# A change to a kernel

A Trainium2 kernel in Tile for eight cores. Each change is traced through the code before it is run; then its result is given, and at the end why.

## The inputs

From the reference program:

~~~python
D_MODEL = 1024
BATCH = 1
SEQ = 256
DEPTH = 2
HEAD_DIM = 64
RWKV_HEADS = (D_MODEL // 2) // HEAD_DIM
FOX_HEADS = (D_MODEL // 2) // HEAD_DIM
RWKV_WIDTH = RWKV_HEADS * HEAD_DIM
FOX_WIDTH = FOX_HEADS * HEAD_DIM
MIX_WIDTH = RWKV_WIDTH + FOX_WIDTH
DECAY_LORA = int(max(32, round(1.8 * RWKV_WIDTH ** 0.5 / 32) * 32))
AAA_LORA = int(max(32, round(1.8 * RWKV_WIDTH ** 0.5 / 32) * 32))
GATE_LORA = int(max(32, round(0.6 * RWKV_WIDTH ** 0.8 / 32) * 32))
RWKV_COLS = 3 * RWKV_WIDTH + DECAY_LORA + AAA_LORA + GATE_LORA
FOX_COLS = 3 * FOX_WIDTH + FOX_HEADS
IN_COLS = RWKV_COLS + FOX_COLS
FOX_BLOCK = 128
CONV_WIDTH = 31
D_FF = 2816
N_EXPERTS = 8
TOP_K = 2
D_FF_EXPERT = 3584
LN_EPS = 1e-5
GN_EPS = 64e-5
DEEPNORM_ALPHA = (2.0 * DEPTH) ** 0.25
DEEPNORM_BETA = (8.0 * DEPTH) ** -0.25
N_EVEN = (DEPTH + 1) // 2
N_ODD = DEPTH // 2
kernel_name = "hybrid_rwkv7_fox_conformer_moe_deepnorm"
~~~

The reference program's inputs, by name, type and shape, before any split over the cores:

~~~text
x: bfloat16 [1, 256, 1024]
mix_w_in: bfloat16 [1, 1024, 3240]
rwkv_mu: bfloat16 [1, 1696]
rwkv_w0: bfloat16 [1, 512]
rwkv_w_up: bfloat16 [1, 32, 512]
rwkv_a0: bfloat16 [1, 512]
rwkv_a_up: bfloat16 [1, 32, 512]
rwkv_g_up: bfloat16 [1, 96, 512]
rwkv_k_k: bfloat16 [1, 8, 64]
rwkv_k_a: bfloat16 [1, 8, 64]
rwkv_r_k: bfloat16 [1, 8, 64]
rwkv_gn_g: bfloat16 [1, 8, 64]
rwkv_gn_b: bfloat16 [1, 8, 64]
fox_b_f: bfloat16 [1, 8]
mix_w_out: bfloat16 [1, 1024, 1024]
mix_ln_g: bfloat16 [1, 1024]
mix_ln_b: bfloat16 [1, 1024]
ffn_w_gate: bfloat16 [1, 1024, 2816]
ffn_w_up: bfloat16 [1, 1024, 2816]
ffn_w_down: bfloat16 [1, 2816, 1024]
ffn_ln_g: bfloat16 [1, 1024]
ffn_ln_b: bfloat16 [1, 1024]
conv_w_pw1: bfloat16 [1, 1024, 2048]
conv_b_pw1: bfloat16 [1, 2048]
conv_w_dw: bfloat16 [1, 31, 1024]
conv_b_dw: bfloat16 [1, 1024]
conv_ln_g: bfloat16 [1, 1024]
conv_ln_b: bfloat16 [1, 1024]
conv_w_pw2: bfloat16 [1, 1024, 1024]
conv_b_pw2: bfloat16 [1, 1024]
conv_post_ln_g: bfloat16 [1, 1024]
conv_post_ln_b: bfloat16 [1, 1024]
moe_w_router: bfloat16 [1, 1024, 8]
moe_w_gate: bfloat16 [1, 8, 1024, 3584]
moe_w_up: bfloat16 [1, 8, 1024, 3584]
moe_w_down: bfloat16 [1, 8, 3584, 1024]
moe_ln_g: bfloat16 [1, 1024]
moe_ln_b: bfloat16 [1, 1024]
~~~

## The kernel

This version passes the check below. Parts that the changes do not touch are left out, as marked.

~~~python
import math
import numpy as np
import concourse.bass as bass
from concourse import mybir
F32 = mybir.dt.float32
BF16 = mybir.dt.bfloat16
F32R = mybir.dt.float32r
U32 = mybir.dt.uint32
ACT = mybir.ActivationFunctionType
ALU = mybir.AluOpType
AX = mybir.AxisListType
ALPHA = 4.0 ** 0.25
LN_EPS = 1e-5
GN_EPS = 64e-5
KAPPA = -math.exp(-0.5)
NB = 7
FFB = 512
def input_shard_spec():
    ax = ("core_a", "core_b", "hbm")
    return {
        "rwkv_w0": (None, ax),
        "rwkv_w_up": (None, None, ax),
        "rwkv_a0": (None, ax),
        "rwkv_a_up": (None, None, ax),
        "rwkv_g_up": (None, None, ax),
        "rwkv_k_k": (None, ax, None),
        "rwkv_k_a": (None, ax, None),
        "rwkv_r_k": (None, ax, None),
        "rwkv_gn_g": (None, ax, None),
        "rwkv_gn_b": (None, ax, None),
        "fox_b_f": (None, ax),
        "ffn_w_gate": (None, None, ax),
        "ffn_w_up": (None, None, ax),
        "ffn_w_down": (None, ax, None),
        "conv_w_dw": (None, None, ax),
        "conv_b_dw": (None, ax),
        "moe_w_gate": (None, ax, None, None),
        "moe_w_up": (None, ax, None, None),
        "moe_w_down": (None, ax, None, None),
    }
def _tables():
    i = np.arange(128)
    s, t = i[:, None], i[None, :]
    up = (s < t)
    upi = (s <= t)
    def within(b):
        return (s // b) == (t // b)
    u16 = up & within(16)
    off = [up & within(2 * b) & ~within(b) for b in (16, 32, 64)]
    ident = np.eye(128)
    masks = [ident, up, upi]
    for m in [u16] + off:
        masks += [m, m.T]
    sel = np.zeros((128, 64))
    for r in range(8):
        for p in range(16):
            for h in range(2):
                sel[16 * r + p, 32 * h + 16 * h + p] = 1.0
    neg = np.where(t > s, -1e30, 0.0)
    ones_up = up.astype(np.float64)
    qe = np.zeros((128, 128))
    for j in range(4):
        qe[j, 32 * j:32 * j + 32] = 1.0
    tb = np.concatenate([m.astype(np.float64) for m in masks] + [sel, neg, ones_up, np.ones((128, 128)), qe], axis=1)
    quarter = np.where((s % 32) == (t % 32), 0.25, 0.0)
    iota = np.tile(np.arange(256)[None, :], (128, 1))
    tf = np.concatenate([ident, np.ones((128, 128)), quarter, iota], axis=1).astype(np.float32)
    return tb, tf
def kernel(tc, ins, outs):
    import ml_dtypes
    nc = tc.nc
    out = outs[0]
    tb_np, tf_np = _tables()
    tb_d = nc.inline_tensor(tb_np.astype(ml_dtypes.bfloat16), name="tabb")
    tf_d = nc.inline_tensor(tf_np, name="tabf")
    NTB = tb_np.shape[1]
    NTF = tf_np.shape[1]
    pid_s = nc.sync.partition_id()
    pid_a = nc.scalar.partition_id()
    pid_g = nc.gpsimd.partition_id()
    I = {k: v for k, v in ins.items()}
    big_cm = tc.sbuf_pool(name="big", bufs=1)
    big = big_cm.__enter__()
    ps_cm = tc.psum_pool(name="ps", bufs=8)
    psp = ps_cm.__enter__()
    cnt = [0]
    def ps(dt=F32):
        cnt[0] += 1
        n = 512 if dt == F32 else 1024
        return psp.tile([128, n], dt, name="ps%d" % cnt[0], tag="ps")
    BLK = 8192
    class Region:
        def __init__(self, base, size):
            self.base, self.size, self.cur = base, size, 0
        def tile(self, shape, dt, name):
            nb = int(np.prod(shape[1:])) * (4 if dt in (F32, U32, F32R) else 2)
            nb = (nb + 31) // 32 * 32
            assert self.cur + nb <= self.size, (name, self.cur, nb, self.size)
            t = big.tile(list(shape), dt, name=name, offset=self.base + self.cur)
            self.cur += nb
            return t
        def reset(self, at=0):
            self.cur = at
    MW = 18 * BLK
    misc = Region(MW, 206 * 1024 - MW)
    regE = Region(5 * BLK, 8 * BLK)
    regC = Region(13 * BLK, 5 * BLK)
    PT = misc.tile
    TB = PT([128, NTB], BF16, "TB")
    TF = PT([128, NTF], F32, "TF")
    o = 0
    mk = {}
    TBO = {}
    for nme in ("ident", "up", "upi", "u16", "u16L", "o16", "o16L", "o32", "o32L", "o64", "o64L"):
        mk[nme] = TB[:, o:o + 128]
        TBO[nme] = o
        o += 128
    sel = [TB[:, o:o + 32], TB[:, o + 32:o + 64]]
    o += 64
    mk["neg"] = TB[:, o:o + 128]
    mk["cup"] = TB[:, o + 128:o + 256]
    onesb = TB[:, o + 256:o + 384]
    qe = TB[0:4, o + 384:o + 512]
    identb = mk["ident"]
    identf, onesf, quarter, iota = TF[:, 0:128], TF[:, 128:256], TF[:, 256:384], TF[:, 384:640]
    X3 = PT([128, 2, 1024], BF16, "X3")
    regZ = Region(misc.base + misc.cur, 28 * 512)
    misc.cur += 28 * 512
    ZT = regZ.tile
    D2 = [None, None]
    D2[1] = PT([128, 2, 1024], BF16, "D2b")
    d1 = [ZT([32, 8, 128], BF16, "d1a"), PT([32, 8, 128], BF16, "d1b")]
    pp = PT([128, 2, 1024], BF16, "pp")
    yall = PT([128, 2, 128], BF16, "yall")
    x_own = ZT([32, 1024], BF16, "x_own")
    lnq = PT([128, 9, 256], BF16, "lnq")
    pcol = PT([128, 60], BF16, "pcol")
# ... lines 138 to 146 left out
    wA = regE.tile([128, 8, 545], BF16, "wA")
    xs = regE.tile([128, 2, 1024], BF16, "xs")
    xT = regE.tile([128, 8, 256], BF16, "xT")
    w_out = regE.tile([128, 8, 1024], BF16, "w_out")
    fg = regE.tile([128, 8, 352], BF16, "fg")
    fu = regE.tile([128, 8, 352], BF16, "fu")
    fd = regE.tile([128, 3, 1024], BF16, "fd")
    X1 = regE.tile([128, 2, 1024], BF16, "X1")
    x1T = regE.tile([128, 8, 256], BF16, "x1T")
    D2[0] = misc.tile([128, 2, 1024], BF16, "D2a")
    RT = regC.tile
# ... lines 158 to 160 left out
    x_d = I["x"]
    win = I["mix_w_in"]
    mu_d = I["rwkv_mu"]
    def col(c, p0, n, src, eng=None, w=1):
        (eng or nc.gpsimd).dma_start(out=pcol[p0:p0 + n, c:c + w], in_=src)
    def colv(src1d):
        return src1d.unsqueeze(1)
    def wseg(dst, src):
        nc.sync.dma_start(out=wA[:, :, dst[0]:dst[1]], in_=src.rearrange("(c p) f -> p c f", p=128))
    iot8 = PT([128, 8], F32, "iot8")
    nc.gpsimd.iota(iot8[:], [[1, 8]], base=0, channel_multiplier=0, allow_small_or_imprecise_dtypes=True)
    mhalf = PT([128, 1], F32, "mhalf")
    nc.vector.memset(pcol[:], 0.0)
    nc.vector.memset(mhalf[:], -0.5)
    onesr = RT([64, 256], F32, "onesr")
    nc.vector.memset(onesr[:], 1.0)
    nc.scalar.dma_start(out=TB[:, 0:128], in_=tb_d[:, 0:128])
    for h in range(2):
        nc.sync.dma_start(out=xs[:, h, :], in_=x_d[0, h * 128:(h + 1) * 128, :])
    wseg((192, 352), win[0, :, 1536:1696])
    wseg((128, 192), win[0, :, bass.ds(pid_s * 64 + 1024, 64)])
    wseg((0, 64), win[0, :, bass.ds(pid_s * 64 + 512, 64)])
    wseg((64, 128), win[0, :, bass.ds(pid_s * 64, 64)])
    col(1, 64, 64, colv(mu_d[0, 1536:1600]))
    col(1, 0, 64, colv(mu_d[0, bass.ds(pid_g * 64 + 1024, 64)]))
    nc.gpsimd.dma_start(out=w_up[64:96, :], in_=I["rwkv_w_up"][0])
    nc.gpsimd.dma_start(out=w_up[96:128, :], in_=I["rwkv_a_up"][0])
    col(0, 0, 64, colv(mu_d[0, bass.ds(pid_g * 64 + 512, 64)]))
    col(0, 64, 64, colv(mu_d[0, bass.ds(pid_g * 64, 64)]))
    col(2, 0, 96, colv(mu_d[0, 1600:1696]))
    nc.gpsimd.dma_start(out=g_up[:], in_=I["rwkv_g_up"][0])
    col(26, 0, 1, colv(I["fox_b_f"][0, :]), nc.scalar)
    nc.scalar.dma_start(out=wA[:, :, 544:545], in_=win[0, :, bass.ds(pid_a + 3232, 1)].rearrange("(c p) f -> p c f", p=128))
    col(3, 0, 64, colv(I["rwkv_w0"][0, :]), nc.scalar)
    col(4, 0, 64, colv(I["rwkv_a0"][0, :]), nc.scalar)
# ... lines 196 to 210 left out
    for h in range(2):
        nc.sync.dma_start(out=x_own[16 * h:16 * h + 16, :], in_=x_d[0, bass.ds(pid_s * 16 + 128 * h, 16), :])
    nc.sync.dma_start(out=fg[:], in_=I["ffn_w_gate"][0].rearrange("(c p) f -> p c f", p=128))
    nc.sync.dma_start(out=fu[:], in_=I["ffn_w_up"][0].rearrange("(c p) f -> p c f", p=128))
    nc.sync.dma_start(out=fd[:, 0:2, :], in_=I["ffn_w_down"][0, 0:256, :].rearrange("(c p) f -> p c f", p=128))
    nc.sync.dma_start(out=fd[0:96, 2, :], in_=I["ffn_w_down"][0, 256:352, :])
    names = ["mix_ln_g", "mix_ln_b", "ffn_ln_g", "ffn_ln_b", "conv_b_pw2", "conv_post_ln_g", "conv_post_ln_b", "moe_ln_g", "moe_ln_b"]
    for n, nm in enumerate(names):
        nc.sync.dma_start(out=lnq[:, n, :], in_=I[nm][0].rearrange("(j f) -> j f", j=4).unsqueeze(1).broadcast_to([4, 32, 256]))
    col2 = PT([128, 60], BF16, "pcol2")
    pc2 = PT([128, 60], F32, "pc2")
    nc.vector.memset(col2[:], 0.0)
    nc.sync.dma_start(out=col2[:, 0:1], in_=colv(I["conv_b_pw1"][0, bass.ds(pid_s * 128, 128)]))
    nc.sync.dma_start(out=col2[:, 1:2], in_=colv(I["conv_b_pw1"][0, bass.ds(pid_s * 128 + 1024, 128)]))
    nc.sync.dma_start(out=col2[:, 2:10], in_=I["conv_ln_g"][0].rearrange("(c p) -> p c", p=128))
    nc.sync.dma_start(out=col2[:, 10:18], in_=I["conv_ln_b"][0].rearrange("(c p) -> p c", p=128))
    nc.sync.dma_start(out=col2[:, 18:49], in_=I["conv_w_dw"][0].rearrange("j c -> c j"))
    bdw = PT([1, 128], BF16, "bdw")
    nc.sync.dma_start(out=bdw[:], in_=I["conv_b_dw"][:, :])
    nc.sync.dma_start(out=wr[:], in_=I["moe_w_router"][0].rearrange("(c p) e -> p c e", p=128))
    eid = PT([128, 1], F32, "eid")
    nc.sync.dma_start(out=eid[:], in_=iot8[:, bass.ds(pid_s, 1)])
    gblk, ublk, dblk = [], [], []
    wgd = I["moe_w_gate"][0, 0].rearrange("(c p) f -> p c f", p=128)
    wud = I["moe_w_up"][0, 0].rearrange("(c p) f -> p c f", p=128)
    wdd = I["moe_w_down"][0, 0].rearrange("(c p) f -> p c f", p=128)
    def gate(d, g):
        if g is not None:
            tc.add_manual_dep(d.ins, g.ins.name, mybir.DependencyInfo(mybir.DependencyClass.Sync, mybir.DependencyReason.DATA), reason="pace")
    def load_blk(i, g=None):
        t = big.tile([128, 8, 512], BF16, name="blk%d" % i, offset=(i % 18) * BLK)
        if i < 14:
            b = i // 2
            src = (wgd if i % 2 == 0 else wud)[:, :, b * FFB:(b + 1) * FFB]
            (gblk if i % 2 == 0 else ublk).append(t)
            gate(nc.sync.dma_start(out=t[:], in_=src), g)
        else:
            b = i - 14
            dblk.append(t)
            gate(nc.sync.dma_start(out=t[:].rearrange("p a b -> p (a b)").rearrange("p (c f) -> p c f", c=4), in_=wdd[:, 4 * b:4 * b + 4, :]), g)
    for i in range(3):
        load_blk(i)
    cc_cm = tc.collective(
        replica_groups=[list(range(8))],
        shared_outs=[d1[0][:], X1[:], D2[0][:], d1[1][:], X3[:], D2[1][:]], sems=8)
    mm = nc.tensor.matmul
    tr = nc.tensor.transpose
    def transpose_x(src, dst, dve=False):
        for hc in range(2):
            for h in range(2):
                pt = ps(BF16)
                for c in range(4):
                    cc_ = hc * 4 + c
                    g_ = tr(pt[:, c * 128:(c + 1) * 128], src[:, h, cc_ * 128:(cc_ + 1) * 128], identb)
                o_ = dst[:, hc * 4:hc * 4 + 4, h * 128:(h + 1) * 128]
                i_ = pt[:, 0:512].rearrange("p (c t) -> p c t", c=4)
                if h == 0 or dve:
                    nc.vector.tensor_copy(o_, i_)
                else:
                    nc.scalar.copy(o_, i_)
        return g_
# ... lines 272 to 275 left out
    transpose_x(xs, xT, dve=True)
    def proj(c0, n, pout, po=0):
        for c in range(8):
            mm(pout[po:po + n, 0:256], wA[:, c, c0:c0 + n], xT[:, c, :], start=(c == 0), stop=(c == 7))
# ... lines 280 to 284 left out
    nc.vector.tensor_scalar(hw[0:64, 3:4], pc[0:64, 6:7], -0.5, 1.0, ALU.mult, ALU.add)
    def shift(pg, n, ci, dst):
        nc.scalar.activation(dst[0:n, :], pg[0:n, 0:256], ACT.Identity, scale=omu[0:n, ci:ci + 1])
        return nc.vector.scalar_tensor_tensor(dst[0:n, 1:256], pg[0:n, 0:255], pc[0:n, ci:ci + 1], dst[0:n, 1:256], ALU.mult, ALU.add)
# ... lines 289 to 329 left out
    KH = KAPPA * 0.5
# ... lines 331 to 367 left out
    KR = RT([64, 2, 2, 128], F32R, "KR")
    def c2(ap):
        return ap.rearrange("p (c t) -> p c t", c=2)
    Bn = RT([64, 256], F32R, "Bn")
# ... lines 372 to 382 left out
    for i in range(2):
        mm(pM[i][:, 128:256], KR[:, i, 0, :], Bn[:, ch[i]], start=True, stop=True)
        mm(pM[i][:, 0:128], Bn[:, ch[i]], KR[:, i, 0, :], start=True, stop=True)
    def two(ap):
        return ap.rearrange("p (a t) -> p a t", a=2)
    ML = [[None] * 4 for _ in range(2)]
    LO = [[None] * 3 for _ in range(2)]
# ... lines 390 to 395 left out
    PP = [[RT3([128, 2, 128], F32R, "PP%d_%d" % (i, l)) for l in range(2)] for i in range(2)]
    WV = [ML[0][0], ML[1][0]]
# ... lines 398 to 405 left out
    for i in range(2):
        nc.gpsimd.tensor_tensor(PP[i][0][:], ML[i][0][:], identf.unsqueeze(1).broadcast_to([128, 2, 128]), ALU.add)
    def ev(i, o_, i_):
        if i == 0:
            nc.vector.tensor_copy(o_, i_)
        else:
            nc.scalar.copy(o_, i_)
    cur = [0, 0]
    def diag2(p):
        return p[:].rearrange("p (a t) -> p a t", a=4)[:, 0:4:3, :]
    def addP(i, lA, rA, lB, rB, last=False):
        pq = ps()
        old, new = PP[i][cur[i]], PP[i][1 - cur[i]]
# ... lines 419 to 426 left out
        src = pq[:, 0:128] if last else diag2(pq)
        d = new[:, 0, :] if last else new[:]
        o_ = old[:, 0, :] if last else old[:]
# ... lines 430 to 434 left out
    def upd(i, ml):
        old = PP[i][cur[i]]
        addP(i, ml[:, 1, :], fl(old[:]), old[:, 0, :], fl(ml[:]))
    def sqr(i, lv):
        o_ = ML[i][lv]
        pm = ps()
        mm(pm[:, 0:256], o_[:, 1, :], fl(o_[:]), start=True, stop=True)
        mm(pm[:, 256:512], o_[:, 0, :], fl(o_[:]), start=True, stop=True)
        ev(i, ML[i][lv + 1][:], diag2(pm))
    def mW(i, l):
        old = PP[i][cur[i]]
        pm = ps()
        mm(pm[:, 0:256], LO[i][l][:, 1, :], fl(old[:]), start=True, stop=True)
        mm(pm[:, 256:512], LO[i][l][:, 0, :], fl(old[:]), start=True, stop=True)
        ev(i, WV[i][:], diag2(pm))
    def mP(i, l):
        old = PP[i][cur[i]]
        addP(i, old[:, 1, :], fl(WV[i][:]), old[:, 0, :], fl(WV[i][:]), last=(l == 2))
    fxs = [None, None]
    def fox1(h):
# ... lines 455 to 463 left out
        Pe = regE.tile([128, 256], BF16, "Pe%d" % h)
# ... lines 465 to 467 left out
    def fox2(h):
        n, fs, Pe = fxs[h]
        pT = ps(BF16)
        for kb in range(h + 1):
            tr(pT[:, 128 * kb:128 * kb + 128], Pe[:, 128 * kb:128 * kb + 128], identb)
        PeT = regE.tile([128, 256], BF16, "PeT%d" % h)
        nc.vector.tensor_copy(PeT[:, 0:n], pT[:, 0:n])
        fxs[h] = (n, fs, PeT)
    def fox3(h):
        n, fs, PeT = fxs[h]
        pO = ps()
        for kb in range(h + 1):
            mm(pO[:, 0:64], PeT[:, 128 * kb:128 * kb + 128], vf[:, kb, :], start=(kb == 0), stop=(kb == h))
        nc.vector.tensor_scalar(yall[:, h, 64:128], pO[:, 0:64], fs[:, 2:3], None, ALU.mult)
    msch = tc.manual_schedule(engines={mybir.EngineType.PE})
# ... lines 483 to 516 left out
    VBK = RT3([128, 4, 64], F32R, "VBK")
# ... lines 518 to 549 left out
    U = RT3([128, 2, 64], F32R, "U")
# ... lines 551 to 585 left out
        py = ps()
# ... lines 587 to 593 left out
        pw_i = nc.gpsimd.tensor_tensor(st6[:, i, 7:8], st6[:, i, 7:8], mhalf[:], ALU.pow)
# ... lines 595 to 598 left out
    S_ = cc.sems
    def exchange(k, dst, src, **kw):
        inc = cc.remote_dma_broadcast_einops(dst, src, remote_sem=S_[k], **kw)
        cc.wait_inc(S_[k], inc, acquire=[dst])
# ... lines 603 to 607 left out
    row_g = [None]
    def row_to_T(src, name):
        pt = ps(BF16)
        for c in range(8):
            row_g[0] = tr(pt[:, 32 * c:32 * c + 32], src[:, 128 * c:128 * c + 128] if len(src.shape) == 2 else src[:, c, :], identb[0:32, 0:32])
        return pt
    def dense_q(lT, w):
        pz = ps()
        for j in range(4):
            for c in range(8):
                mm(pz[32 * j:32 * j + 32, 0:256], lT[:, 32 * c:32 * c + 32], w[:, c, 256 * j:256 * j + 256],
                   start=(c == 0), stop=(c == 7), tile_position=(0, 32 * j))
        return pz
    def ln_q(pz, gi, bi):
        nc.vector.tensor_tensor(zq[:], pz[:, 0:256], resid[:], ALU.add)
        nc.vector.bn_stats(sm[:, 0:6], zq[:])
        nc.vector.bn_aggr(sm[:, 6:8], sm[:, 0:6])
        nc.vector.scalar_tensor_tensor(sm[:, 7:8], sm[:, 6:7], sm[:, 6:7], sm[:, 7:8], ALU.mult, ALU.add)
        pst = ps()
        mm(pst[:, 0:2], quarter, sm[:, 6:8], start=True, stop=True)
        nc.vector.tensor_copy(sm[:, 8:10], pst[:, 0:2])
        nc.vector.tensor_tensor(sm[:, 10:11], sm[:, 8:9], sm[:, 8:9], ALU.mult)
        nc.vector.tensor_scalar(sm[:, 11:12], sm[:, 9:10], sm[:, 10:11], LN_EPS, ALU.subtract, ALU.add)
        nc.gpsimd.tensor_tensor(sm[:, 12:13], sm[:, 11:12], mhalf[:], ALU.pow)
        nc.vector.tensor_scalar(zq2[:], zq[:], sm[:, 8:9], sm[:, 12:13], ALU.subtract, ALU.mult)
        nc.vector.tensor_tensor(zq2[:], zq2[:], lnq[:, gi, :], ALU.mult)
        nc.vector.tensor_tensor(xq[:], zq2[:], lnq[:, bi, :], ALU.add)
    def to_rows():
        for half in range(2):
            pw_ = ps()
            for j2 in range(2):
                j = half * 2 + j2
                mm(pw_[0:32, 256 * j2:256 * j2 + 256], identb[:, 32 * j:32 * j + 32], xq[:], start=True, stop=True)
            if half == 0:
                nc.vector.tensor_copy(own32[:, 0:512], pw_[0:32, :])
            else:
                nc.scalar.copy(own32[:, 512:1024], pw_[0:32, :])
    def next_resid(bias=None):
        if bias is None:
            nc.scalar.mul(resid[:], xq[:], ALPHA)
        else:
            nc.vector.scalar_tensor_tensor(resid[:], xq[:], ALPHA, lnq[:, bias, :], ALU.mult, ALU.add)
    aT = PT([128, 256], BF16, "aT")
    pt = row_to_T(d1[0], "y")
    regC.reset()
    pw1 = RT([128, 8, 256], BF16, "pw1")
    X2 = RT([128, 2, 1024], BF16, "X2")
    x2T = RT([128, 8, 256], BF16, "x2T")
    diag = RT([128, 31, 128], BF16, "diag")
    hp = RT([128, 288], BF16, "hp")
    hc = RT([128, 2, 128], BF16, "hc")
    cn = RT([32, 1024], BF16, "cn")
    pw2 = RT([128, 8, 1024], BF16, "pw2")
    w1 = I["conv_w_pw1"]
    for a in range(2):
        gate(nc.sync.dma_start(out=pw1[:, :, 128 * a:128 * a + 128], in_=w1[0, :, bass.ds(pid_s * 128 + 1024 * a, 128)].rearrange("(c p) f -> p c f", p=128)), row_g[0])
    gate(nc.sync.dma_start(out=pw2[:], in_=I["conv_w_pw2"][0].rearrange("(c p) f -> p c f", p=128)), row_g[0])
    with tc.issue_after(pw_i.ins):
        nc.gpsimd.tensor_copy(pc2[:], col2[:])
        for j in range(31):
            nc.gpsimd.tensor_scalar(diag[:, j, :], identb, pc2[:, 18 + j:19 + j], None, ALU.mult)
    nc.vector.tensor_copy(aT[:], pt[:, 0:256])
    pz = dense_q(aT, w_out)
    ln_q(pz, 0, 1)
    to_rows()
    exchange(1, X1[:], own32[:], repeat="R (h p) f -> S (R p) h f", sizes={"h": 2})
    next_resid()
    g1_ = transpose_x(X1, x1T)
    for i in (3, 4, 5):
        load_blk(i, g1_)
    hT = regE.tile([128, 3, 256], BF16, "hTf")
    sg = regE.tile([128, 2, 256], F32, "sgf")
    fw = (128, 128, 96)
    for t in range(3):
        pgu = ps()
        n = fw[t]
        for a, w in enumerate((fg, fu)):
            for c in range(8):
                mm(pgu[0:n, 256 * a:256 * a + 256], w[:, c, 128 * t:128 * t + n], x1T[:, c, :], start=(c == 0), stop=(c == 7))
        nc.scalar.activation(sg[0:n, t % 2], pgu[0:n, 0:256], ACT.Silu)
        nc.vector.tensor_tensor(hT[0:n, t, :], sg[0:n, t % 2], pgu[0:n, 256:512], ALU.mult)
    for h in range(2):
# ... lines 690 to 699 left out
    def sum_q(D):
        pz = ps()
        for j in range(4):
            for h in range(2):
                row_g[0] = mm(pz[32 * j:32 * j + 32, 0:256], sel[h], D[:, h, 256 * j:256 * j + 256], start=(h == 0), stop=(h == 1), tile_position=(0, 32 * j))
        return pz
# ... lines 706 to 713 left out
    S_ = [None] * 3 + list(cc.sems)
# ... lines 715 to 741 left out
    nc.vector.bn_aggr(sm[0:32, 28:30], sm[0:32, 16:28])
    nc.vector.tensor_scalar(sm[0:32, 29:30], sm[0:32, 29:30], LN_EPS, None, ALU.add)
    nc.gpsimd.tensor_tensor(sm[0:32, 30:31], sm[0:32, 29:30], mhalf[0:32, :], ALU.pow)
    nc.vector.tensor_scalar(cn[:], dd, sm[0:32, 28:29], sm[0:32, 30:31], ALU.subtract, ALU.mult)
    pt = row_to_T(cn, "cn")
    for i in (12, 13, 14):
        load_blk(i, row_g[0])
    aT2 = PT([128, 256], BF16, "aT2")
    for c in range(8):
        nc.scalar.activation(aT2[:, 32 * c:32 * c + 32], pt[:, 32 * c:32 * c + 32], ACT.Silu, scale=pc2[:, 2 + c:3 + c], bias=pc2[:, 10 + c:11 + c])
    pz = dense_q(aT2, pw2)
    ln_q(pz, 5, 6)
    to_rows()
    exchange(5, X3[:], own32[:], repeat="R (h p) f -> S (R p) h f", sizes={"h": 2})
    next_resid()
    x3T = big.tile([128, 8, 256], BF16, name="x3T", offset=misc.base + misc.cur)
    misc.cur += 4096
    g5_ = transpose_x(X3, x3T)
    for i in range(15, 21):
        load_blk(i, g5_ if i < 18 else None)
    plg = ps()
    for h in range(2):
        for c in range(8):
            mm(plg[:, 8 * h:8 * h + 8], x3T[:, c, 128 * h:128 * h + 128], wr[:, c, :], start=(c == 0), stop=(c == 7))
    rt = PT([128, 2, 32], F32, "rt")
    ri = PT([128, 2, 8], U32, "ri")
    gm = PT([128, 2, 2], F32, "gm")
    for h in range(2):
        nc.vector.tensor_copy(rt[:, h, 0:8], plg[:, 8 * h:8 * h + 8])
        nc.vector.max(rt[:, h, 8:16], rt[:, h, 0:8])
        nc.vector.max_index(ri[:, h], rt[:, h, 8:16], rt[:, h, 0:8])
    for h in range(2):
        nc.vector.tensor_copy(rt[:, h, 16:18], ri[:, h, 0:2])
        nc.vector.tensor_scalar(rt[:, h, 18:20], rt[:, h, 16:18], eid[:, 0:1], None, ALU.is_equal)
        nc.vector.tensor_tensor(rt[:, h, 20:21], rt[:, h, 8:9], rt[:, h, 9:10], ALU.subtract)
        nc.scalar.activation(rt[:, h, 21:22], rt[:, h, 20:21], ACT.Tanh, scale=0.5)
        nc.vector.tensor_scalar(rt[:, h, 22:23], rt[:, h, 21:22], 0.5, 0.5, ALU.mult, ALU.add)
        nc.vector.tensor_scalar(rt[:, h, 23:24], rt[:, h, 21:22], -0.5, 0.5, ALU.mult, ALU.add)
        nc.vector.tensor_tensor(rt[:, h, 24:26], rt[:, h, 22:24], rt[:, h, 18:20], ALU.mult)
        nc.vector.tensor_tensor(gm[:, h, 0:1], rt[:, h, 18:19], rt[:, h, 19:20], ALU.add)
        nc.vector.tensor_tensor(gm[:, h, 1:2], rt[:, h, 24:25], rt[:, h, 25:26], ALU.add)
    gmb = PT([128, 2], BF16, "gmb")
    nc.vector.tensor_copy(gmb[:], gm[:, :, 0])
    ppos = ps()
    mm(ppos[:, 0:1], mk["cup"], gmb[:, 0:1], start=True, stop=True)
    mm(ppos[:, 1:2], mk["cup"], gmb[:, 1:2], start=True, stop=False)
    mm(ppos[:, 1:2], onesb, gmb[:, 0:1], start=False, stop=True)
    pos = PT([128, 2], F32, "pos")
    nc.vector.tensor_copy(pos[:], ppos[:, 0:2])
    pct = ps()
    mm(pct[0:1, 0:1], gmb[:, 0:1], onesb[:, 0:1], start=True, stop=False)
    mm(pct[0:1, 0:1], gmb[:, 1:2], onesb[:, 0:1], start=False, stop=True)
    cnti = PT([1, 1], mybir.dt.int32, "cnti")
    nc.vector.tensor_scalar(cnti[:], pct[0:1, 0:1], 1.0, None, ALU.max)
    SR = {}
    for e in (nc.tensor, nc.vector, nc.scalar):
        nreg = e.value_load(cnti[0:1, 0:1], min_val=1, max_val=256)
        SR[e] = e.shape_register(0)
        e.move_shape([SR[e]], [[(1, nreg)]])
    def dy(e, ap):
        return ap.shape_from_register(SR[e])
    Pd = PT([128, 2, 256], BF16, "Pd")
    Pg = PT([128, 2, 256], BF16, "Pg")
    for h in range(2):
        nc.vector.tensor_scalar(Pd[:, h, :], iota, pos[:, h:h + 1], gm[:, h, 0:1], ALU.is_equal, ALU.mult)
        nc.gpsimd.tensor_scalar(Pg[:, h, :], Pd[:, h, :], gm[:, h, 1:2], None, ALU.mult)
    xg = x3T
    for c in range(8):
        pgx = ps()
        for h in range(2):
            mm(dy(nc.tensor, pgx[:, 0:256]), X3[:, h, 128 * c:128 * c + 128], dy(nc.tensor, Pd[:, h, :]), start=(h == 0), stop=(h == 1))
        if c % 2 == 0:
            nc.vector.tensor_copy(dy(nc.vector, xg[:, c, :]), dy(nc.vector, pgx[:, 0:256]))
        else:
            nc.scalar.activation(dy(nc.scalar, xg[:, c, :]), dy(nc.scalar, pgx[:, 0:256]), ACT.Copy)
    PgT = PT([128, 2, 2, 128], BF16, "PgT")
    pgt = ps(BF16)
    for sb in range(2):
        for h in range(2):
            tr(pgt[:, (sb * 2 + h) * 128:(sb * 2 + h) * 128 + 128], Pg[:, h, 128 * sb:128 * sb + 128], identb)
    nc.vector.tensor_copy(PgT[:].rearrange("p a b c -> p (a b c)"), pgt[:, 0:512])
    regZ.reset()
    hm = ZT([128, 28, 256], BF16, "hm")
    sg2 = PT([128, 2, 256], BF16, "sg2")
    up2 = PT([128, 2, 256], BF16, "up2")
    nc.gpsimd.memset(sg2[:], 0.0)
    nc.gpsimd.memset(up2[:], 0.0)
    for t in range(28):
        pgu = ps()
        b, o0 = t // 4, (t % 4) * 128
        for a, w in enumerate((gblk[b], ublk[b])):
            for c in range(8):
                mm(dy(nc.tensor, pgu[:, 256 * a:256 * a + 256]), w[:, c, o0:o0 + 128], dy(nc.tensor, xg[:, c, :]), start=(c == 0), stop=(c == 7))
        nc.scalar.activation(dy(nc.scalar, sg2[:, t % 2]), dy(nc.scalar, pgu[:, 0:256]), ACT.Silu)
        nc.vector.tensor_copy(dy(nc.vector, up2[:, t % 2]), dy(nc.vector, pgu[:, 256:512]))
        nc.vector.tensor_tensor(hm[:, t, :], sg2[:, t % 2], up2[:, t % 2], ALU.mult)
    yT = PT([128, 8, 256], BF16, "yT") if False else x3T
    ysl = D2[0]
    ptr_ = [ps(BF16), ps(BF16)]
    yTt = [PT([128, 256], BF16, "yTt0"), PT([128, 256], BF16, "yTt1")]
    for y_ in yTt:
        nc.gpsimd.memset(y_[:], 0.0)
    for dd_ in range(8):
        py = ps()
        for t in range(28):
            wv = dblk[t // 4][:].rearrange("p a b -> p (a b)").rearrange("p (c f) -> p c f", c=4)
            mm(dy(nc.tensor, py[:, 0:256]), wv[:, t % 4, 128 * dd_:128 * dd_ + 128], dy(nc.tensor, hm[:, t, :]), start=(t == 0), stop=(t == 27))
        nc.vector.tensor_copy(dy(nc.vector, yTt[dd_ % 2][:]), dy(nc.vector, py[:, 0:256]))
        for sb in range(2):
            tr(ptr_[sb][:, 128 * dd_:128 * dd_ + 128], yTt[dd_ % 2][:, 128 * sb:128 * sb + 128], identb)
    ysb = PT([128, 2, 1024], BF16, "ysb") if False else X3
    nc.vector.tensor_copy(ysb[:, 0, :], ptr_[0][:])
    nc.scalar.copy(ysb[:, 1, :], ptr_[1][:])
    for h in range(2):
        for q in range(2):
            pd = ps()
            for sb in range(2):
                mm(pd[:], PgT[:, sb, h, :], ysb[:, sb, 512 * q:512 * q + 512], start=(sb == 0), stop=(sb == 1))
            if q == 0:
                nc.vector.tensor_copy(pp[:, h, 0:512], pd[:])
            else:
                nc.scalar.copy(pp[:, h, 512:1024], pd[:])
    exchange(6, D2[1][:], pp[:], rearrange="R (S p) h f -> S (R p) h f")
    pz = sum_q(D2[1])
    ln_q(pz, 7, 8)
    to_rows()
    exchange(7, D2[0][:], own32[:], repeat="R (h p) f -> S (R p) h f", sizes={"h": 2})
    nc.sync.dma_start(out=out[0].rearrange("(h q) f -> q h f", h=2), in_=D2[0][:])
    cc_cm.__exit__(None, None, None)
    ps_cm.__exit__(None, None, None)
    big_cm.__exit__(None, None, None)
~~~

## The check

Each version is built for the chip and then run in the instruction-level simulator with its race detector on. The run must end, and the outputs must be finite and agree with the reference within bounds. A version can fail by a data race, a semaphore race, a deadlock, NaN or inf, wrong values, a read of memory that it has not written, or a refusal by the build. The simulator fills memory that was never written with NaN and refuses most reads of bytes that still belong to an earlier tile. Tile gives a tile its slot at its first write; tiles of one tag take their slots in the order in which the code first writes them, while other ready work may be reordered; a deadlock over slots is found when the kernel is built. The race detector takes semaphore waits and drains, with what follows from them, as order. Queue order serves between TensorE's matmuls and transposes, except in the row-tile case below; on another engine it does not order a compute instruction's write after an earlier compute instruction's read, whatever the distance. It also counts as data races, when nothing orders them, two engines on one PSUM bank and 32-partition quadrant, reads included; two matmuls from different row tiles of one tiling mode into one bank and quadrant; and two Pool instructions in which different Q7 cores both read or both write the same 16 partitions, the cores being counted from each operand's start partition. A wait on an engine's compute instruction covers its earlier compute instructions. Most reads of SBUF or PSUM bytes last written under another tensor's name are refused, padding included.

## Change 1, to the kernel above

~~~diff
--- before.py
+++ after.py
@@ -34,9 +34,9 @@
         "ffn_w_down": (None, ax, None),
         "conv_w_dw": (None, None, ax),
         "conv_b_dw": (None, ax),
-        "moe_w_gate": (None, ax, None, None),
-        "moe_w_up": (None, ax, None, None),
-        "moe_w_down": (None, ax, None, None),
+        "moe_w_gate": (None, None, None, ax),
+        "moe_w_up": (None, None, None, ax),
+        "moe_w_down": (None, None, ax, None),
     }
 def _tables():
     i = np.arange(128)
@@ -63,8 +63,7 @@
         qe[j, 32 * j:32 * j + 32] = 1.0
     tb = np.concatenate([m.astype(np.float64) for m in masks] + [sel, neg, ones_up, np.ones((128, 128)), qe], axis=1)
     quarter = np.where((s % 32) == (t % 32), 0.25, 0.0)
-    iota = np.tile(np.arange(256)[None, :], (128, 1))
-    tf = np.concatenate([ident, np.ones((128, 128)), quarter, iota], axis=1).astype(np.float32)
+    tf = np.concatenate([ident, np.ones((128, 128)), quarter], axis=1).astype(np.float32)
     return tb, tf
 def kernel(tc, ins, outs):
     import ml_dtypes
@@ -93,7 +92,7 @@
         def __init__(self, base, size):
             self.base, self.size, self.cur = base, size, 0
         def tile(self, shape, dt, name):
-            nb = int(np.prod(shape[1:])) * (4 if dt in (F32, U32, F32R) else 2)
+            nb = int(np.prod(shape[1:])) * (2 if dt == BF16 else 4)
             nb = (nb + 31) // 32 * 32
             assert self.cur + nb <= self.size, (name, self.cur, nb, self.size)
             t = big.tile(list(shape), dt, name=name, offset=self.base + self.cur)
@@ -122,7 +121,7 @@
     onesb = TB[:, o + 256:o + 384]
     qe = TB[0:4, o + 384:o + 512]
     identb = mk["ident"]
-    identf, onesf, quarter, iota = TF[:, 0:128], TF[:, 128:256], TF[:, 256:384], TF[:, 384:640]
+    identf, onesf, quarter = TF[:, 0:128], TF[:, 128:256], TF[:, 256:384]
     X3 = PT([128, 2, 1024], BF16, "X3")
     regZ = Region(misc.base + misc.cur, 28 * 512)
     misc.cur += 28 * 512
@@ -170,6 +169,8 @@
     iot8 = PT([128, 8], F32, "iot8")
     nc.gpsimd.iota(iot8[:], [[1, 8]], base=0, channel_multiplier=0, allow_small_or_imprecise_dtypes=True)
     mhalf = PT([128, 1], F32, "mhalf")
+    iotab = PT([128, 256], BF16, "iotab")
+    nc.gpsimd.iota(iotab[:], [[1, 256]], base=0, channel_multiplier=0, allow_small_or_imprecise_dtypes=True)
     nc.vector.memset(pcol[:], 0.0)
     nc.vector.memset(mhalf[:], -0.5)
     onesr = RT([64, 256], F32, "onesr")
@@ -228,26 +229,27 @@
     bdw = PT([1, 128], BF16, "bdw")
     nc.sync.dma_start(out=bdw[:], in_=I["conv_b_dw"][:, :])
     nc.sync.dma_start(out=wr[:], in_=I["moe_w_router"][0].rearrange("(c p) e -> p c e", p=128))
-    eid = PT([128, 1], F32, "eid")
-    nc.sync.dma_start(out=eid[:], in_=iot8[:, bass.ds(pid_s, 1)])
-    gblk, ublk, dblk = [], [], []
-    wgd = I["moe_w_gate"][0, 0].rearrange("(c p) f -> p c f", p=128)
-    wud = I["moe_w_up"][0, 0].rearrange("(c p) f -> p c f", p=128)
-    wdd = I["moe_w_down"][0, 0].rearrange("(c p) f -> p c f", p=128)
     def gate(d, g):
         if g is not None:
             tc.add_manual_dep(d.ins, g.ins.name, mybir.DependencyInfo(mybir.DependencyClass.Sync, mybir.DependencyReason.DATA), reason="pace")
+    blk = {}
+    NSL = 15
     def load_blk(i, g=None):
-        t = big.tile([128, 8, 512], BF16, name="blk%d" % i, offset=(i % 18) * BLK)
-        if i < 14:
-            b = i // 2
-            src = (wgd if i % 2 == 0 else wud)[:, :, b * FFB:(b + 1) * FFB]
-            (gblk if i % 2 == 0 else ublk).append(t)
-            gate(nc.sync.dma_start(out=t[:], in_=src), g)
+        e, k = i // 3, i % 3
+        off = (i % NSL) * BLK
+        if k < 2:
+            if k == 0:
+                t = big.tile([128, 8, 896], BF16, name="blk%d" % i, offset=off)
+            else:
+                t = blk[i - 1]
+            src = I["moe_w_gate" if k == 0 else "moe_w_up"][0, e].rearrange("(c p) f -> p c f", p=128)
+            gate(nc.sync.dma_start(out=t[:, :, 448 * k:448 * k + 448], in_=src), g)
         else:
-            b = i - 14
-            dblk.append(t)
-            gate(nc.sync.dma_start(out=t[:].rearrange("p a b -> p (a b)").rearrange("p (c f) -> p c f", c=4), in_=wdd[:, 4 * b:4 * b + 4, :]), g)
+            t = big.tile([128, 4, 1024], BF16, name="blk%d" % i, offset=off)
+            wd_ = I["moe_w_down"][0, e]
+            gate(nc.sync.dma_start(out=t[:, 0:3, :], in_=wd_[64:448, :].rearrange("(c p) f -> p c f", p=128)), g)
+            gate(nc.sync.dma_start(out=t[:, 3, :], in_=wd_[0:128, :]), g)
+        blk[i] = t
     for i in range(3):
         load_blk(i)
     cc_cm = tc.collective(
@@ -653,19 +655,18 @@
     pw1 = RT([128, 8, 256], BF16, "pw1")
     X2 = RT([128, 2, 1024], BF16, "X2")
     x2T = RT([128, 8, 256], BF16, "x2T")
-    diag = RT([128, 31, 128], BF16, "diag")
     hp = RT([128, 288], BF16, "hp")
     hc = RT([128, 2, 128], BF16, "hc")
+    diag = RT([128, 31, 128], BF16, "diag")
     cn = RT([32, 1024], BF16, "cn")
     pw2 = RT([128, 8, 1024], BF16, "pw2")
     w1 = I["conv_w_pw1"]
     for a in range(2):
         gate(nc.sync.dma_start(out=pw1[:, :, 128 * a:128 * a + 128], in_=w1[0, :, bass.ds(pid_s * 128 + 1024 * a, 128)].rearrange("(c p) f -> p c f", p=128)), row_g[0])
     gate(nc.sync.dma_start(out=pw2[:], in_=I["conv_w_pw2"][0].rearrange("(c p) f -> p c f", p=128)), row_g[0])
-    with tc.issue_after(pw_i.ins):
-        nc.gpsimd.tensor_copy(pc2[:], col2[:])
-        for j in range(31):
-            nc.gpsimd.tensor_scalar(diag[:, j, :], identb, pc2[:, 18 + j:19 + j], None, ALU.mult)
+    nc.vector.tensor_copy(pc2[:], col2[:])
+    for j in range(31):
+        nc.scalar.activation(diag[:, j, :], identb, ACT.Copy, scale=pc2[:, 18 + j:19 + j])
     nc.vector.tensor_copy(aT[:], pt[:, 0:256])
     pz = dense_q(aT, w_out)
     ln_q(pz, 0, 1)
@@ -757,110 +758,189 @@
     x3T = big.tile([128, 8, 256], BF16, name="x3T", offset=misc.base + misc.cur)
     misc.cur += 4096
     g5_ = transpose_x(X3, x3T)
-    for i in range(15, 21):
-        load_blk(i, g5_ if i < 18 else None)
     plg = ps()
     for h in range(2):
         for c in range(8):
             mm(plg[:, 8 * h:8 * h + 8], x3T[:, c, 128 * h:128 * h + 128], wr[:, c, :], start=(c == 0), stop=(c == 7))
+    regS = Region(15 * BLK, 3 * BLK)
     rt = PT([128, 2, 32], F32, "rt")
     ri = PT([128, 2, 8], U32, "ri")
-    gm = PT([128, 2, 2], F32, "gm")
+    me = PT([128, 2, 4, 8], F32, "me")
     for h in range(2):
         nc.vector.tensor_copy(rt[:, h, 0:8], plg[:, 8 * h:8 * h + 8])
         nc.vector.max(rt[:, h, 8:16], rt[:, h, 0:8])
         nc.vector.max_index(ri[:, h], rt[:, h, 8:16], rt[:, h, 0:8])
-    for h in range(2):
-        nc.vector.tensor_copy(rt[:, h, 16:18], ri[:, h, 0:2])
-        nc.vector.tensor_scalar(rt[:, h, 18:20], rt[:, h, 16:18], eid[:, 0:1], None, ALU.is_equal)
-        nc.vector.tensor_tensor(rt[:, h, 20:21], rt[:, h, 8:9], rt[:, h, 9:10], ALU.subtract)
-        nc.scalar.activation(rt[:, h, 21:22], rt[:, h, 20:21], ACT.Tanh, scale=0.5)
-        nc.vector.tensor_scalar(rt[:, h, 22:23], rt[:, h, 21:22], 0.5, 0.5, ALU.mult, ALU.add)
-        nc.vector.tensor_scalar(rt[:, h, 23:24], rt[:, h, 21:22], -0.5, 0.5, ALU.mult, ALU.add)
-        nc.vector.tensor_tensor(rt[:, h, 24:26], rt[:, h, 22:24], rt[:, h, 18:20], ALU.mult)
-        nc.vector.tensor_tensor(gm[:, h, 0:1], rt[:, h, 18:19], rt[:, h, 19:20], ALU.add)
-        nc.vector.tensor_tensor(gm[:, h, 1:2], rt[:, h, 24:25], rt[:, h, 25:26], ALU.add)
-    gmb = PT([128, 2], BF16, "gmb")
-    nc.vector.tensor_copy(gmb[:], gm[:, :, 0])
+    nc.vector.tensor_copy(rt[:, :, 16:18], ri[:, :, 0:2])
+    for h in range(2):
+        for k in range(2):
+            nc.vector.tensor_scalar(me[:, h, k, :], iot8[:], rt[:, h, 16 + k:17 + k], None, ALU.is_equal)
+    mb16 = PT([128, 2, 8], BF16, "mb16")
+    nc.vector.tensor_tensor(me[:, :, 2, :], me[:, :, 0, :], me[:, :, 1, :], ALU.add)
+    nc.vector.tensor_copy(mb16[:], me[:, :, 2, :])
     ppos = ps()
-    mm(ppos[:, 0:1], mk["cup"], gmb[:, 0:1], start=True, stop=True)
-    mm(ppos[:, 1:2], mk["cup"], gmb[:, 1:2], start=True, stop=False)
-    mm(ppos[:, 1:2], onesb, gmb[:, 0:1], start=False, stop=True)
-    pos = PT([128, 2], F32, "pos")
-    nc.vector.tensor_copy(pos[:], ppos[:, 0:2])
+    mm(ppos[:, 0:8], mk["cup"], mb16[:, 0, :], start=True, stop=True)
+    mm(ppos[:, 8:16], mk["cup"], mb16[:, 1, :], start=True, stop=False)
+    mm(ppos[:, 8:16], onesb, mb16[:, 0, :], start=False, stop=True)
     pct = ps()
-    mm(pct[0:1, 0:1], gmb[:, 0:1], onesb[:, 0:1], start=True, stop=False)
-    mm(pct[0:1, 0:1], gmb[:, 1:2], onesb[:, 0:1], start=False, stop=True)
-    cnti = PT([1, 1], mybir.dt.int32, "cnti")
-    nc.vector.tensor_scalar(cnti[:], pct[0:1, 0:1], 1.0, None, ALU.max)
+    for h in range(2):
+        mm(pct[0:1, 0:8], onesb[:, 0:1], mb16[:, h, :], start=(h == 0), stop=(h == 1))
+    cnti = PT([1, 2, 8], mybir.dt.int32, "cnti")
+    cntf = PT([1, 8], F32, "cntf")
+    nc.vector.tensor_scalar(cnti[:, 0, :], pct[0:1, 0:8], 1.0, None, ALU.max)
+    nc.vector.tensor_scalar(cntf[:], pct[0:1, 0:8], 128.5, 511.0, ALU.is_gt, ALU.mult)
+    nc.vector.tensor_scalar(cnti[:, 1, :], cntf[:], 1.0, None, ALU.add)
+    posm = PT([128, 2, 8], F32, "posm")
+    nc.vector.scalar_tensor_tensor(posm[:], ppos[:, 0:16].rearrange("p (h e) -> p h e", h=2), 1.0, me[:, :, 2, :], ALU.add, ALU.mult)
+    nc.vector.tensor_scalar(posm[:], posm[:], -1.0, None, ALU.add)
+    nc.vector.tensor_tensor(rt[:, :, 20:21], rt[:, :, 8:9], rt[:, :, 9:10], ALU.subtract)
+    nc.scalar.activation(rt[:, :, 21:22], rt[:, :, 20:21], ACT.Tanh, scale=0.5)
+    nc.vector.tensor_scalar(rt[:, :, 22:23], rt[:, :, 21:22], 0.5, 0.5, ALU.mult, ALU.add)
+    nc.vector.tensor_scalar(rt[:, :, 23:24], rt[:, :, 21:22], -0.5, 0.5, ALU.mult, ALU.add)
+    for h in range(2):
+        nc.vector.tensor_scalar(me[:, h, 3, :], me[:, h, 0, :], rt[:, h, 22:23], None, ALU.mult)
+        nc.vector.scalar_tensor_tensor(me[:, h, 3, :], me[:, h, 1, :], rt[:, h, 23:24], me[:, h, 3, :], ALU.mult, ALU.add)
+    ghl = PT([128, 2, 8, 2], BF16, "ghl")
+    nc.vector.tensor_copy(ghl[:, :, :, 0], me[:, :, 3, :])
+    nc.vector.tensor_tensor(ghl[:, :, :, 1], me[:, :, 3, :], ghl[:, :, :, 0], ALU.subtract)
     SR = {}
-    for e in (nc.tensor, nc.vector, nc.scalar):
-        nreg = e.value_load(cnti[0:1, 0:1], min_val=1, max_val=256)
-        SR[e] = e.shape_register(0)
-        e.move_shape([SR[e]], [[(1, nreg)]])
-    def dy(e, ap):
-        return ap.shape_from_register(SR[e])
-    Pd = PT([128, 2, 256], BF16, "Pd")
-    Pg = PT([128, 2, 256], BF16, "Pg")
-    for h in range(2):
-        nc.vector.tensor_scalar(Pd[:, h, :], iota, pos[:, h:h + 1], gm[:, h, 0:1], ALU.is_equal, ALU.mult)
-        nc.gpsimd.tensor_scalar(Pg[:, h, :], Pd[:, h, :], gm[:, h, 1:2], None, ALU.mult)
-    xg = x3T
-    for c in range(8):
-        pgx = ps()
+    ci = cnti[:].rearrange("p a e -> p (a e)")
+    for e, et in ((nc.tensor, mybir.EngineType.PE), (nc.vector, mybir.EngineType.DVE), (nc.scalar, mybir.EngineType.Activation)):
+        _, vals = nc.values_load_multi_w_load_instructions(ci, [et], min_val=1, max_val=512, skip_runtime_bounds_check_because="counts are clamped to at least 1 and cannot exceed the 256 tokens; widths are 1 or 512")
+        for x in range(8):
+            rs = [e.shape_register(4 * x + q) for q in range(3)]
+            e.move_shape(rs, [[(1, vals[x])], [(1, vals[8 + x])], [(1, vals[x]), (256, 2)]])
+            SR[e, x] = rs
+    def dy(e, x, ap, k=0):
+        return ap.shape_from_register(SR[e, x][k])
+    Pd = regS.tile([128, 8, 2, 256], BF16, "Pd")
+    PdT = regS.tile([128, 8, 2, 256], BF16, "PdT")
+    xgs = [regS.tile([128, 8, 256], BF16, "xg%d" % q) for q in range(2)]
+    regZ.reset()
+    hms = [ZT([128, 4, 256], BF16, "hm%d" % q) for q in range(2)]
+    sgs = ZT([128, 4, 256], BF16, "sg2")
+    ups = ZT([128, 4, 256], BF16, "up2")
+    gsl = ZT([128, 16], F32, "gsl")
+    ysb = [None] * 8
+    ysb[0] = D2[0]
+    ysb[1] = ZT([128, 2, 1024], BF16, "y1")
+    ysb[2] = x3T[:].rearrange("p a b -> p (a b)").rearrange("p (a b) -> p a b", a=2)
+    nc.gpsimd.memset(sgs[:], 0.0)
+    nc.gpsimd.memset(ups[:], 0.0)
+    for q in range(2):
+        nc.gpsimd.memset(hms[q][64:128, 3, :], 0.0)
+    def disp_mask(x):
         for h in range(2):
-            mm(dy(nc.tensor, pgx[:, 0:256]), X3[:, h, 128 * c:128 * c + 128], dy(nc.tensor, Pd[:, h, :]), start=(h == 0), stop=(h == 1))
-        if c % 2 == 0:
-            nc.vector.tensor_copy(dy(nc.vector, xg[:, c, :]), dy(nc.vector, pgx[:, 0:256]))
-        else:
-            nc.scalar.activation(dy(nc.scalar, xg[:, c, :]), dy(nc.scalar, pgx[:, 0:256]), ACT.Copy)
-    PgT = PT([128, 2, 2, 128], BF16, "PgT")
-    pgt = ps(BF16)
-    for sb in range(2):
-        for h in range(2):
-            tr(pgt[:, (sb * 2 + h) * 128:(sb * 2 + h) * 128 + 128], Pg[:, h, 128 * sb:128 * sb + 128], identb)
-    nc.vector.tensor_copy(PgT[:].rearrange("p a b c -> p (a b c)"), pgt[:, 0:512])
-    regZ.reset()
-    hm = ZT([128, 28, 256], BF16, "hm")
-    sg2 = PT([128, 2, 256], BF16, "sg2")
-    up2 = PT([128, 2, 256], BF16, "up2")
-    nc.gpsimd.memset(sg2[:], 0.0)
-    nc.gpsimd.memset(up2[:], 0.0)
-    for t in range(28):
-        pgu = ps()
-        b, o0 = t // 4, (t % 4) * 128
-        for a, w in enumerate((gblk[b], ublk[b])):
+            nc.vector.tensor_scalar(Pd[:, x, h, :], iotab[:], posm[:, h, x:x + 1], None, ALU.is_equal)
+    def disp_T(x):
+        pt = ps(BF16)
+        for sb in range(2):
+            for h in range(2):
+                tr(pt[:, (sb * 2 + h) * 128:(sb * 2 + h) * 128 + 128], Pd[:, x, h, 128 * sb:128 * sb + 128], identb)
+        nc.scalar.copy(PdT[:, x].rearrange("p a b -> p (a b)"), pt[:, 0:512])
+        pgl = ps()
+        for sb in range(2):
+            for h in range(2):
+                mm(pgl[:, 2 * sb:2 * sb + 2], Pd[:, x, h, 128 * sb:128 * sb + 128], ghl[:, h, x, :], start=(h == 0), stop=(h == 1))
+        pv_ = pgl[:, 0:4].rearrange("p (a b) -> p a b", a=2)
+        nc.vector.reduce_sum(gsl[:, 2 * x:2 * x + 2], pv_, axis=AX.X)
+    def disp(x):
+        xg = xgs[x % 2]
+        for cp in range(4):
+            pgx = ps()
+            for k in range(2):
+                c = 2 * cp + k
+                for h in range(2):
+                    mm(dy(nc.tensor, x, pgx[:, 256 * k:256 * k + 256]), X3[:, h, 128 * c:128 * c + 128], dy(nc.tensor, x, Pd[:, x, h, :]), start=(h == 0), stop=(h == 1))
+            o_, i_ = xg[:, 2 * cp:2 * cp + 2, :], two(pgx[:])
+            if cp % 2 == 0:
+                nc.vector.tensor_copy(dy(nc.vector, x, o_, 2), dy(nc.vector, x, i_, 2))
+            else:
+                nc.scalar.activation(dy(nc.scalar, x, o_, 2), dy(nc.scalar, x, i_, 2), ACT.Copy)
+    def gup(x):
+        xg, hm = xgs[x % 2], hms[x % 2]
+        gu = blk[3 * x]
+        def tile_(po, w):
             for c in range(8):
-                mm(dy(nc.tensor, pgu[:, 256 * a:256 * a + 256]), w[:, c, o0:o0 + 128], dy(nc.tensor, xg[:, c, :]), start=(c == 0), stop=(c == 7))
-        nc.scalar.activation(dy(nc.scalar, sg2[:, t % 2]), dy(nc.scalar, pgu[:, 0:256]), ACT.Silu)
-        nc.vector.tensor_copy(dy(nc.vector, up2[:, t % 2]), dy(nc.vector, pgu[:, 256:512]))
-        nc.vector.tensor_tensor(hm[:, t, :], sg2[:, t % 2], up2[:, t % 2], ALU.mult)
-    yT = PT([128, 8, 256], BF16, "yT") if False else x3T
-    ysl = D2[0]
-    ptr_ = [ps(BF16), ps(BF16)]
-    yTt = [PT([128, 256], BF16, "yTt0"), PT([128, 256], BF16, "yTt1")]
-    for y_ in yTt:
-        nc.gpsimd.memset(y_[:], 0.0)
-    for dd_ in range(8):
-        py = ps()
-        for t in range(28):
-            wv = dblk[t // 4][:].rearrange("p a b -> p (a b)").rearrange("p (c f) -> p c f", c=4)
-            mm(dy(nc.tensor, py[:, 0:256]), wv[:, t % 4, 128 * dd_:128 * dd_ + 128], dy(nc.tensor, hm[:, t, :]), start=(t == 0), stop=(t == 27))
-        nc.vector.tensor_copy(dy(nc.vector, yTt[dd_ % 2][:]), dy(nc.vector, py[:, 0:256]))
+                mm(dy(nc.tensor, x, po), w(c), dy(nc.tensor, x, xg[:, c, :]), start=(c == 0), stop=(c == 7))
+        def silu(o_, i_, k=0):
+            nc.scalar.activation(dy(nc.scalar, x, o_, k), dy(nc.scalar, x, i_, k), ACT.Silu)
+        def win(k):
+            return lambda c: gu[:, c, 128 * k:128 * k + 128]
+        bA, bB, bC, bD = ps(), ps(), ps(), ps()
+        for k in range(2):
+            tile_(bA[:, 256 * k:256 * k + 256], win(k))
+        A, B = two(bA[:]), two(bB[:])
+        silu(sgs[0:64, 0:2, :], A[64:128], 2)
+        silu(sgs[64:128, 0, :], A[0:64, 1])
+        silu(sgs[0:64, 3, :], A[0:64, 0])
+        for k in range(2):
+            tile_(bB[:, 256 * k:256 * k + 256], win(2 + k))
+        silu(sgs[64:128, 1:3, :], B[0:64], 2)
+        silu(sgs[0:64, 2, :], B[64:128, 0])
+        nc.vector.tensor_copy(dy(nc.vector, x, ups[0:64, 3, :]), dy(nc.vector, x, B[64:128, 1]))
+        for k in range(2):
+            tile_(bC[:, 256 * k:256 * k + 256], win(4 + k))
+        nc.vector.tensor_copy(dy(nc.vector, x, ups[:, 0:2, :], 2), dy(nc.vector, x, two(bC[:]), 2))
+        nc.vector.tensor_tensor(hm[:, 0:2, :], sgs[:, 0:2, :], ups[:, 0:2, :], ALU.mult)
+        tile_(bD[:, 0:256], win(6))
+        nc.vector.tensor_copy(dy(nc.vector, x, ups[:, 2, :]), dy(nc.vector, x, bD[:, 0:256]))
+        nc.vector.tensor_tensor(hm[:, 2, :], sgs[:, 2, :], ups[:, 2, :], ALU.mult)
+        nc.vector.tensor_tensor(hm[0:64, 3, :], sgs[0:64, 3, :], ups[0:64, 3, :], ALU.mult)
+    def down(x):
+        hm, wd = hms[x % 2], blk[3 * x + 2]
+        if ysb[x] is None:
+            ysb[x] = big.tile([128, 2, 1024], BF16, name="y%d" % x, offset=9 * BLK + (x - 3) * 4096)
         for sb in range(2):
-            tr(ptr_[sb][:, 128 * dd_:128 * dd_ + 128], yTt[dd_ % 2][:, 128 * sb:128 * sb + 128], identb)
-    ysb = PT([128, 2, 1024], BF16, "ysb") if False else X3
-    nc.vector.tensor_copy(ysb[:, 0, :], ptr_[0][:])
-    nc.scalar.copy(ysb[:, 1, :], ptr_[1][:])
+            for q in range(2):
+                pd = ps()
+                for k in range(4):
+                    n = 128
+                    l_, r_, o_ = hm[0:n, k, 128 * sb:128 * sb + 128], wd[0:n, k, 512 * q:512 * q + 512], pd[:]
+                    if sb == 1:
+                        r_, o_ = dy(nc.tensor, x, r_, 1), dy(nc.tensor, x, o_, 1)
+                    mm(o_, l_, r_, start=(k == 0), stop=(k == 3))
+                yo, yi, sc = ysb[x][:, sb, 512 * q:512 * q + 512], pd[:], gsl[:, 2 * x + sb:2 * x + sb + 1]
+                if q == 0:
+                    if sb == 1:
+                        yo, yi = dy(nc.vector, x, yo, 1), dy(nc.vector, x, yi, 1)
+                    nc.vector.tensor_scalar(yo, yi, sc, None, ALU.mult)
+                else:
+                    if sb == 1:
+                        yo, yi = dy(nc.scalar, x, yo, 1), dy(nc.scalar, x, yi, 1)
+                    nc.scalar.activation(yo, yi, ACT.Copy, scale=sc)
+    msch = tc.manual_schedule(engines={mybir.EngineType.PE})
+    msch.__enter__()
+    disp_mask(0)
+    disp(0)
+    disp_mask(1)
+    disp_T(0)
+    for x in range(8):
+        if x < 7:
+            disp(x + 1)
+            if x < 6:
+                disp_mask(x + 2)
+            disp_T(x + 1)
+        gup(x)
+        if x > 0:
+            down(x - 1)
+            if x - 1 < 3:
+                for i in range(3):
+                    load_blk(15 + 3 * (x - 1) + i)
+    down(7)
+    order = [(0, 0)] + [(x, 1) for x in range(8)] + [(x, 0) for x in range(1, 8)]
     for h in range(2):
         for q in range(2):
             pd = ps()
-            for sb in range(2):
-                mm(pd[:], PgT[:, sb, h, :], ysb[:, sb, 512 * q:512 * q + 512], start=(sb == 0), stop=(sb == 1))
+            for n_, (x, sb) in enumerate(order):
+                r_, o_ = ysb[x][:, sb, 512 * q:512 * q + 512], pd[:]
+                if sb == 1:
+                    r_, o_ = dy(nc.tensor, x, r_, 1), dy(nc.tensor, x, o_, 1)
+                mm(o_, PdT[:, x, sb, 128 * h:128 * h + 128], r_, start=(n_ == 0), stop=(n_ == 15), skip_group_check=True)
             if q == 0:
                 nc.vector.tensor_copy(pp[:, h, 0:512], pd[:])
             else:
                 nc.scalar.copy(pp[:, h, 512:1024], pd[:])
+    msch.__exit__(None, None, None)
     exchange(6, D2[1][:], pp[:], rearrange="R (S p) h f -> S (R p) h f")
     pz = sum_q(D2[1])
     ln_q(pz, 7, 8)
~~~

### Trace

1. The diff, in order.
 - Specs: `moe_w_gate` and `moe_w_up` shard the ff axis (448 of 3584 columns), `moe_w_down` its rows. Every core now holds a slice of all eight experts.
 - `_tables`/`TF`: iota is dropped. `iotab` (BF16, 512 B) is written by Pool iota. Region sizing counts 4 bytes for any type other than BF16.
 - `eid` is removed. `load_blk` uses `NSL = 15`: a gate/up tile of 14336 B over two slots and a down tile of 8192 B in one.
 - regC: `diag` moves behind `hp` and `hc`. Its builders move from Pool to ScalarE, and `pc2` moves to VectorE.
 - Routing covers all experts: `me`, `mb16`, `posm`, `ghl`, `cnti` [1,2,8], 24 shape registers per engine.
 - `regS` at 15*BLK; regZ is reset for `hms`, `sgs`, `ups`, `gsl`, `y1`; four Pool memsets are added.
 - `disp`, `gup`, `down` and the combine run under a PE manual schedule.

2. Are the weight slots sound? For i=0, off=0 and the tile is 8*896*2=14336 B, under 16384. i=2 lies at 2*BLK. i=12 covers 12 to 13.75 BLK, i=14 lies at 14*BLK. i=15 wraps to 0, i=23 to 8. The reload sits after `down(x - 1)` for x-1=0,1,2: `load_blk(15 + 3 * (x - 1) + i)` replaces blocks 0–8, whose reads in `gup` and `down` were written earlier. `gu = blk[3 * x]` for x=7 is block 21, loaded after `down(2)`. The calls for blocks 6 to 11 are in left-out lines and are not guessed at.

3. Does the down slice line up? `wd_[64:448, :]` fills chunks 0–2 with ff rows 64–191, 192–319, 320–447, and chunk 3 gets rows 0–127. In `gup`, window 0 is gate 0–127, window 3 is gate 384–447 with up 0–63, window 4 is up 64–191. `silu(sgs[0:64, 0:2, :], A[64:128], 2)` gives gate 64–127 and 192–255. `A[0:64, 1]` gives 128–191, `B[0:64]` gives 256–319 and 384–447, `B[64:128, 0]` gives 320–383, `A[0:64, 0]` gives 0–63. Up 0–63 comes from `B[64:128, 1]`. All match. Chunk 3's upper half is multiplied by `hms[q][64:128, 3, :]`, set to zero.

4. Are the routing numbers right? `posm` is (pos+1)*mask-1: the position for members, -1 otherwise. iotab's 0..255 are exact in BF16, so `is_equal` is exact. The counts row is max(count,1), the second row 1 or 512 by `128.5, 511.0`. With count ≤128, sb=1 is one column wide in `down` and again in the combine, and its `PdT` rows are zero. `gsl` sums high and low gate parts, and is zero for empty slots. Shape-register dimension order is builder behaviour and is not guessed at.

5. Is anything read before it is written? Beyond the count, `sgs` and `ups` hold zero from the memsets or an earlier expert's finite value, so `hm` is finite. `xg` and PSUM are read at the widths written. The first combine matmul, `(0, 0)`, is full width with start, the last `(7, 0)` full width with stop. The TensorE lines see only finite bytes under their own names.

6. Do the overlays fit? regS: 8192+8192+2*4096=24576, exactly 3*BLK. regZ: 4096+2048+2048+64+4096=12352 of 14336. regC: 12288+576+512+7936+2048+16384=39744 of 40960. y3–y7 occupy 9 to 11.5 BLK, over blocks 9 and 11. `y3` is first written in `down(3)`, after `gup(3)`; `y7` lies over block 11, last read in `down(3)`. misc loses more than it gains.

7. Can a peer's final exchange overwrite `ysb[0] = D2[0]` early? A peer sends exchange 7 only after its wait on exchange 6, which needs this core's `pp`, copied out after every combine matmul that reads `ysb[0]`. That chain of semaphores orders it.

8. PSUM: `bB` is read by ScalarE and by VectorE in quadrants 2 and 3. Both belong to one tile, and Tile serializes same-bank accesses of two engines within a tensor. In `disp` the k=0 group ends before the k=1 start clears the bank's bits; the Trainium skill's page on PSUM says a start clears bits and not data. The slots are freed by copies that wait on nothing later on PE.

9. The new Pool memsets, neighbour by neighbour: `nc.gpsimd.memset(sgs[:], 0.0)`, `nc.gpsimd.memset(ups[:], 0.0)`, then twice `nc.gpsimd.memset(hms[q][64:128, 3, :], 0.0)`. Cores are counted from each operand's start partition. In the first two, partitions 64–79 are the share of core 4. In the third the operand starts at 64, so partitions 64–79 are the share of core 0, and 112–127 of core 3 against core 7 before. Different cores thus write the same 16 partitions in two Pool instructions.
 Does a wait stand between? `sgs`, `ups` and `hms` are disjoint in regZ: 0–4095 hms, 4096–6143 sgs, 6144–8191 ups. No memset reads what another writes, so no data dependency between them gives a semaphore. The Trainium skill's GPSIMD page says consecutive Pool instructions are no barrier between the Q7 cores and that a wait on the producer's completion semaphore is needed where one reads partitions that a different core wrote in the one before. The check counts this pair with no condition on equal bytes. It stays open.

10. Did this kind of pair exist before? The printed Pool compute all starts at partition 0 (`PP`, `st6`, `sm`, the old `sg2`, `up2`), so its cores always agree. The memsets at 64 are the first that do not.

11. The other engine moves: `diag` by ScalarE takes a `[128,1]` scale pointer in SBUF, which the ACTIVATE page allows. The copies from partition 64 to 0 have one input each, so VectorE's two-quadrant hang does not apply.

12. Weighing: arithmetic, slots, widths and the cross-core reuse close on printed lines. What remains is step 9, met on any schedule that puts `ups`' or `sgs`' memset and an `hms` memset on Pool with no wait between, which the source order gives. The doubt is whether the builder happens to place a wait there. The forecast is a data race between the Pool memsets.

Verdict before the run: it fails with a data race (chance of passing: 38 in 100).

### Result

The version passed the check.

## Why change 1 passed

A near version deadlocked:

~~~text
concourse.bass_interp.DeadlockException: Deadlock detected!
Tile blk15_1791 (needed by I-1792, InstDMACopy from kernel.py::246) is waiting for a slot of tag 'offset=0 bytes=14336 bufs=1 align_bytes=32' of pool 'big' (bufs=1); all of that tag's slots are held by blk0_208.
Tile blk17_1794 (needed by I-1795, InstDMACopy from kernel.py::250) is waiting for a slot of tag 'offset=16384 bytes=8192 bufs=1 align_bytes=32' of pool 'big' (bufs=1); all of that tag's slots are held by blk2_211.
[cut]
~~~

From that version to this one:

~~~diff
--- before.py
+++ after.py
@@ -93,5 +93,5 @@
             self.base, self.size, self.cur = base, size, 0
         def tile(self, shape, dt, name):
-            nb = int(np.prod(shape[1:])) * (4 if dt in (F32, U32, F32R) else 2)
+            nb = int(np.prod(shape[1:])) * (2 if dt == BF16 else 4)
             nb = (nb + 31) // 32 * 32
             assert self.cur + nb <= self.size, (name, self.cur, nb, self.size)
~~~

The easiest place to break is `cnti = PT([1, 2, 8], mybir.dt.int32, "cnti")`, followed at once by `cntf = PT([1, 8], F32, "cntf")`. `cnti` holds 2*8*4 = 64 bytes. The new `(2 if dt == BF16 else 4)` advances the region by 64, so `cntf` lies behind it.

The near version has the old expression. Int32 is absent from `(F32, U32, F32R)`, so it counts 16*2 = 32 bytes, and `cntf` starts on the second half of `cnti`. `cntf` then needs `cnti` released. But `cnti` is written last by `nc.vector.tensor_scalar(cnti[:, 1, :], cntf[:], ...)`, which reads `cntf`, and is read later still by the register loads. Neither can proceed.

The printed message names only later victims: `blk15_1791` waits for `blk0_208`, and `blk17_1794` for `blk2_211`. Their readers in `gup` and `down` take widths from `cnti`. The cut part likely names the pair, but the single differing line settles it. The deciding rule is Tile's: a tile's slot is released only after everything that accesses the tile. The message shows only that slots are held.

In the kernel before the change `cnti` was [1, 1]: 4 bytes inside a 32-byte pad, so the short count did no harm.

On a chip. No chip run of this version is shown, and a pass in the simulator leaves that open.

The trace in hindsight. Step 9 went wrong. It found that `nc.gpsimd.memset(hms[q][64:128, 3, :], 0.0)` starts at 64 and so uses other cores than the memsets of `sgs` and `ups`, and it also wrote that these tiles are disjoint in regZ. The check as printed counts such a pair with no condition on shared bytes, so that reading was not the false step. The false step was to conclude from the source order that no wait stands between, which step 12 repeats. The built order can hold a wait that the source does not show. `hms` at 0–4095, `sgs` at 4096–6143 and `ups` at 6144–8191 share no bytes. The passing version has this arrangement.

Step 1 noted that sizing now "counts 4 bytes for any type other than BF16", but no step asked which tile needed it. Step 6 closed misc with "misc loses more than it gains", a total, not an adjacency. Multiplying out `cnti` would have shown the line's purpose. Step 1 also calls four Pool memsets added; those of `sg2` and `up2` already stood.

To carry over. When a change enlarges a tile of a dtype that a hand-written size function does not list, compute its real bytes against the region's advance and look at the next tile placed. For Pool instructions in which different cores both read or both write the same partitions, ask whether a wait stands between them in the built order, not only in the source order; disjoint bytes alone do not clear the pair.
